# A change to a kernel

A Trainium2 kernel in Tile for eight cores. Each change is traced through the code before it is run; then its result is given, and at the end why.

## The inputs

From the reference program:

~~~python
D_MODEL = 1024
BATCH = 1
SEQ = 256
DEPTH = 2
HEAD_DIM = 64
HEADS_PER_GROUP = 4
ATTN_GROUPS = ((128, 1), (512, 4), (2048, 16))
N_GROUPS = len(ATTN_GROUPS)
ATTN_HEADS = HEADS_PER_GROUP * N_GROUPS
QKV_W = ATTN_HEADS * HEAD_DIM
ATTN_OUT_W = HEADS_PER_GROUP * HEAD_DIM
CONV_W = D_MODEL
CONV_K = 31
D_FF = 2816
ROPE_THETA = 10000.0
EPS = 1e-6
N_BRANCH = 2
N_IN = 3 * QKV_W + 2 * CONV_W + N_BRANCH * D_MODEL
SPLITS = (QKV_W, 2 * QKV_W, 3 * QKV_W, 3 * QKV_W + 2 * CONV_W)
N_MOD = 9
NEG_INF = -1e30
kernel_name = "hybrid_dilated_attn_conformer_conv_macaron"
_drawn_inputs = setup_float32
def setup_float32(seed: int = 0) -> dict:
    key = jax.random.key(0)
    ks = jax.random.split(key, 20)
    f32 = jnp.float32
    nrm = lambda k, shape, scale: (jax.random.normal(k, shape, f32) * scale)
    return {
        "x": nrm(ks[0], (BATCH, SEQ, D_MODEL), 1.0),
        "c": nrm(ks[1], (BATCH, D_MODEL), 1.0),
        "ada_w": nrm(ks[2], (DEPTH, D_MODEL, N_MOD * D_MODEL), 0.5 * D_MODEL ** -0.5),
        "ada_b": nrm(ks[3], (DEPTH, N_MOD * D_MODEL), 0.02),
        "norm_g": 1.0 + nrm(ks[4], (DEPTH, 3, D_MODEL), 0.02),
        "ffn_wg": nrm(ks[5], (DEPTH, 2, D_MODEL, D_FF), D_MODEL ** -0.5),
        "ffn_wu": nrm(ks[6], (DEPTH, 2, D_MODEL, D_FF), D_MODEL ** -0.5),
        "ffn_wd": nrm(ks[7], (DEPTH, 2, D_FF, D_MODEL), D_FF ** -0.5),
        "w_in": nrm(ks[8], (DEPTH, D_MODEL, N_IN), D_MODEL ** -0.5),
        "attn_wo": nrm(ks[9], (DEPTH, ATTN_OUT_W, D_MODEL), ATTN_OUT_W ** -0.5),
        "conv_w": nrm(ks[10], (DEPTH, CONV_K, CONV_W), CONV_K ** -0.5),
        "conv_b": nrm(ks[11], (DEPTH, CONV_W), 0.02),
        "conv_ln_g": 1.0 + nrm(ks[12], (DEPTH, CONV_W), 0.02),
        "conv_ln_b": nrm(ks[13], (DEPTH, CONV_W), 0.02),
        "conv_wo": nrm(ks[14], (DEPTH, CONV_W, D_MODEL), CONV_W ** -0.5),
        "w_out": nrm(ks[15], (DEPTH, D_MODEL, D_MODEL), D_MODEL ** -0.5),
        "final_g": 1.0 + nrm(ks[16], (D_MODEL,), 0.02),
    }
def setup_float32(seed=0):
    import zlib
    import numpy as np
    out = dict(_drawn_inputs(seed))
    spreads = {}
    factors = {'ada_b': 2.75,
     'norm_g': 7.876,
     'conv_b': 29.986,
     'conv_ln_g': 57.306,
     'conv_ln_b': 51.159,
     'final_g': 8.21}
    for name, (base, spread) in spreads.items():
        noise = np.random.default_rng([zlib.crc32(name.encode()), seed]).standard_normal(out[name].shape)
        drawn = base * np.exp(spread * noise) if base else spread * noise
        out[name] = __import__('jax').numpy.asarray(drawn.astype(out[name].dtype))
    for name, factor in factors.items():
        out[name] = (out[name] * factor).astype(out[name].dtype)
    return out
def setup_inputs():
    return {k: jnp.asarray(v).astype(jnp.bfloat16) for k, v in setup_float32(0).items()}
~~~

## The kernel

This version passes the check below. Parts that the changes do not touch are left out, as marked.

~~~python
from contextlib import ExitStack
import heapq
import numpy as np
import ml_dtypes
import concourse.bass as bass
from concourse import mybir
BF = mybir.dt.bfloat16
F32 = mybir.dt.float32
HF = mybir.dt.float16
I32 = mybir.dt.int32
ALU = mybir.AluOpType
ACTF = mybir.ActivationFunctionType
AX = mybir.AxisListType
RG = [list(range(8))]
DEPTH = 2
D = 1024
EPS = 1e-6
NCH = 2
PART_OF_GATE = (1, 2, 2)
FILL = 0.9
TC = 128
TL = 16
KT = 8
FW = [128, 128, 96]
MAGIC = 1595932672.0
RS0, RS1, RS2 = 3.1702726378772197, -2.6554011322111015, 0.663144764791419
class Order:
    def __init__(self, slots, idle):
        self.heap, self.n, self.now = [], 0, 0.0
        self.free, self.at, self.parked = {}, {}, {}
        self.slots, self.taken, self.done, self.queue = slots, {}, {}, {}
        self.idle = idle
    def push(self, t, gen, value=None):
        self.n += 1
        heapq.heappush(self.heap, (t, self.n, gen, value))
    def spawn(self, gen, wait=0.0):
        self.push(self.now + wait, gen)
    def set(self, event):
        self.at[event] = self.now
        for gen in self.parked.pop(event, ()):
            self.push(self.now, gen)
    def hold(self, eng, time):
        self.free[eng] = max(self.now, self.free.get(eng, 0.0)) + time
    def slot_free(self, tag):
        k = self.taken.get(tag, 0) - self.slots[tag]
        return k < 0 or k in self.done.setdefault(tag, set())
    def take(self, tag):
        k = self.taken.get(tag, 0)
        self.taken[tag] = k + 1
        return k
    def give(self, tag, k):
        self.done.setdefault(tag, set()).add(k)
        while self.queue.get(tag) and self.slot_free(tag):
            self.push(self.now, self.queue[tag].pop(0), self.take(tag))
# ... lines 55 to 83 left out
def input_shard_spec():
    A = ("core_a", "core_b", "hbm")
# ... lines 86 to 99 left out
def _consts():
# ... lines 101 to 113 left out
    cos = np.tile(np.cos(ang), (4, 1))
    sin = np.tile(np.sin(ang), (4, 1))
    rope = np.concatenate([cos, sin], axis=1).astype(np.float32)
# ... lines 117 to 125 left out
def kernel(tc, ins, outs):
# ... lines 127 to 134 left out
    with ExitStack() as ctx, tc.sbuf_pool(name="wts", bufs=1) as wp, tc.sbuf_pool(name="work", bufs=2) as sp, \
            tc.psum_pool(name="ps", bufs=1) as ps:
        def nm(p):
            cnt[0] += 1
            return f"{p}_{cnt[0]}"
        def W(tag, shape, dt=BF, bufs=1):
            return wp.tile(shape, dt, name=nm(tag), tag=tag, bufs=bufs)
        def S(tag, shape, dt=HF, bufs=1):
            return sp.tile(shape, dt, name=nm(tag), tag=tag, bufs=bufs)
        PB = {"A": 4, "D": 2, "M": 2}
        def P(tag, shape, dt=F32):
            return ps.tile(shape, dt, name=nm("ps" + tag), tag="ps" + tag, bufs=PB[tag])
        hist = []
        nout = [3]
        def small(o, i):
            nc.scalar.dma_start(out=o, in_=i)
        def load(o, i, paced=True):
            b = nc.sync.dma_start(out=o, in_=i)
            if paced:
                if len(hist) >= nout[0]:
                    tc.add_manual_dep(
                        b.ins, hist[-nout[0]].ins.name,
                        mybir.DependencyInfo(mybir.DependencyClass.Sync, mybir.DependencyReason.DATA),
                        reason="pace loads")
                hist.append(b)
            return b
        def free(o, i):
            load(o, i, paced=False)
# ... lines 163 to 170 left out
        PARTS = ((0, 16), (16, 40), (40, 72))
        ada_t = {}
        def load_ada(l, part, n0, n1):
            lo, hi = PARTS[part][0] * 128, PARTS[part][1] * 128
            if (l, part) not in ada_t:
                ada_t[l, part] = W(f"ada{part}", [128, hi - lo])
            t = ada_t[l, part]
            for a in range(n0 * 128, n1 * 128, 1024):
                load(t[:, a - lo:a - lo + 1024], ins["ada_w"][l, :, a:a + 1024])
        ffn_t = {}
        def load_gu(l, i):
            wg = W("wg", [128, KT, 352], bufs=3)
            wu = W("wu", [128, KT, 352], bufs=3)
            ffn_t[l, i] = [wg, wu, None]
            for t, n in ((wg, "ffn_wg"), (wu, "ffn_wu")):
                v = ins[n][l, i].rearrange("(k p) f -> p k f", p=128)
                for k0, k1 in ((0, 3), (3, 6), (6, 8)):
                    load(t[:, k0:k1, :], v[:, k0:k1, :])
        def load_wd(l, i):
            wd = W("wd", [128, 3, D], bufs=3)
            ffn_t[l, i][2] = wd
            for k in range(2):
                load(wd[:, k, :], ins["ffn_wd"][l, i, k * 128:(k + 1) * 128, :])
            load(wd[0:96, 2, :], ins["ffn_wd"][l, i, 256:352, :])
        vec_t = {}
        def load_vec(l, q):
            va = S("vecA", [96, 128], BF, bufs=2)
            q(va[0:72, :], ins["ada_b"][l].rearrange("(t p) -> t p", p=128))
            q(va[72:96, :], ins["norm_g"][l].rearrange("i (t p) -> (i t) p", p=128))
            vec_t[l] = [va, None, None]
        def load_vec2(l):
            vb = S("vecB", [41, 128], BF, bufs=2)
            free(vb[0:31, :], ins["conv_w"][l])
            free(vb[31:32, :], ins["conv_ln_g"][l:l + 1, :])
            free(vb[32:33, :], ins["conv_ln_b"][l:l + 1, :])
            free(vb[33:41, :], ins["final_g"][:].rearrange("(t p) -> t p", p=128))
            br = S("vecC", [1, 128], BF, bufs=2)
            free(br[:], ins["conv_b"][l:l + 1, :])
            vec_t[l][1:] = [vb, br]
        mix_t = {}
# ... lines 211 to 235 left out
        nc.vector.tensor_copy(ident_h[:], ident)
        wrm = W("wrm", [128, 512], HF)
        nc.vector.memset(wrm[:], 0.5)
        qzs = []
        for c in range(NCH):
            t = W(f"qz{c}", [128, 2, TC], HF)
            nc.vector.memset(t[:], 0.0)
            qzs.append(t)
        recv = {}
        for c in range(NCH):
            recv["h", c] = S(f"hT{c}", [128, 8, KT, TL])
            recv["r", c] = S(f"rcv{c}", [128, 8, KT, TL])
            recv["s", c] = S(f"sT{c}", [128, 8, TC])
            recv["o", c] = S(f"oT{c}", [128, 8, TC])
            recv["st", c] = S(f"ste{c}", [128, 8, 2], F32)
            recv["ml", c] = S(f"mle{c}", [128, 8, 4], F32)
            recv["f", c] = S(f"fo{c}", [128, KT, 128], BF)
        for p, (n0, n1) in enumerate(PARTS):
            recv["ada", p] = S(f"ade{p}", [128, 8, n1 - n0], F32)
        NSEM = 2 * len(PARTS) + DEPTH * NCH * 10 + NCH
        cc = ctx.enter_context(tc.collective(
            replica_groups=RG, shared_outs=[t[:] for t in recv.values()], sems=NSEM))
        used = [0]
        def exchange(key, i, **pat):
            o = recv[key][:]
            sem = cc.sems[used[0]]
            used[0] += 1
            inc = cc.remote_dma_broadcast_einops(o, i, remote_sem=sem, **pat)
            cc.wait_inc(sem, inc, acquire=[o])
            return recv[key]
        load_vec(0, small)
        load_ada(0, 0, 0, 16)
        for c in range(NCH):
            free(xr[c * TL:(c + 1) * TL, :], ins["x"][0, bass.ds(pid * TL + c * TC, TL), :])
        load_gu(0, 0)
        load_ada(0, 1, 16, 24)
        load_wd(0, 0)
        load_vec2(0)
        load_ada(0, 1, 24, 40)
        rope = W("rope", [128, 512], F32)
        load(rope[:], rope_d[:, :])
        masks = W("masks", [128, 384])
        load(masks[:], mask_d[bass.ds(hsel // 2, 1)].rearrange("o p f -> (o p) f"))
# ... lines 279 to 294 left out
        ET = mybir.EngineType
# ... lines 296 to 302 left out
        V, A_, T = nc.vector, nc.scalar, nc.tensor
        HOP = 0.13
        MM = 0.06
        SEND = 2.1
        TINY = 1.25
        od = Order(PB, None)
        xs, mod, vA, vB, diag, st = {}, {}, {}, {}, {}, {}
        def bc_t(v):
            return v.unsqueeze(2).to_broadcast([128, KT, TL])
        def warm():
            gap = yield ("gap",)
            n = min(int((gap - 0.35) * FILL / 0.24), 12)
            if n > 0 and od.slot_free("A") and not od.queue.get("A"):
                k = od.take("A")
                t = P("A", [128, 512])
                for _ in range(n):
                    T.matmul(t[:], lhsT=ident_h[:], rhs=wrm[:], start=True, stop=True)
                od.give("A", k)
        def rsqrt(v, n, tag):
            y0 = S(tag + "y0", [128, n], I32)
            V.tensor_scalar(y0[:], v.bitcast(I32), -0.5, MAGIC, ALU.mult, ALU.add)
            y = y0[:].bitcast(F32)
            yield ("dve", 0.08, HOP)
            t = S(tag + "t", [128, n], F32)
            V.tensor_tensor(t[:], y, v, ALU.mult)
            yield ("dve", 0.08, HOP)
            a = S(tag + "a", [128, n], F32)
            V.tensor_tensor(a[:], t[:], y, ALU.mult)
            yield ("dve", 0.08, HOP)
            b = S(tag + "b", [128, n], F32)
            V.scalar_tensor_tensor(b[:], a[:], RS1, a[:], ALU.add, ALU.mult)
            yield ("dve", 0.08, HOP)
            z = S(tag + "z", [128, n], F32)
            V.scalar_tensor_tensor(z[:], b[:], RS0, y, ALU.add, ALU.mult)
            yield ("dve", 0.08, HOP)
            return z[:]
        def ada(l, part, early=None):
            n0, n1 = PARTS[part]
            n = n1 - n0
            k = yield ("slot", "A")
            pt = P("A", [128, n])
            w = ada_t[l, part]
            for t in range(n):
                T.matmul(pt[:, t:t + 1], lhsT=w[:, t * 128:(t + 1) * 128], rhs=sc[:], start=True, stop=True)
            yield ("pe", 0.026 * n, HOP)
            loc = S(f"adl{part}", [128, n], F32)
            V.tensor_copy(loc[:], pt[:])
            od.give("A", k)
            yield ("dve", 0.1, HOP)
            exchange(("ada", part), loc[:], repeat="R p f -> S p R f")
            yield (None, 0.0, TINY)
            yield ("on", ("vA", l))
            red = S(f"adr{part}", [128, n], F32)
            V.tensor_reduce(red[:], recv["ada", part][:].rearrange("p r t -> p t r"), AX.X, ALU.add)
            yield ("dve", 0.3, HOP)
            m = S(f"mod{part}", [128, n], F32, bufs=2)
            V.tensor_tensor(m[:], red[:], vA[l][:, n0:n1], ALU.add)
            yield ("dve", 0.1, HOP)
            for j in range(n0 // 8, n1 // 8):
                src = m[:, j * 8 - n0:j * 8 - n0 + 8]
                i, kind = j // 3, j % 3
                if kind == 0:
                    mod[l, i, "B"] = src
                elif kind == 1:
                    a = S(f"A{i}", [128, KT], F32, bufs=2)
                    V.scalar_tensor_tensor(a[:], src, 1.0, vA[l][:, 72 + i * 8:80 + i * 8], ALU.add, ALU.mult)
                    mod[l, i, "A"] = a[:]
                else:
                    a = S(f"G{i}", [128, KT], F32, bufs=2)
                    V.tensor_scalar(a[:], src, 0.5 if i == 1 else 8.0, None, ALU.mult)
                    mod[l, i, "G"] = a[:]
            yield ("dve", 0.08 * (n // 8), HOP)
            od.set(("mod", l, part))
        def vecs(l):
            k = yield ("slot", "M")
            pa = P("M", [128, 96], BF)
            T.transpose(pa[:], vec_t[l][0][:], ident[0:96, 0:96])
            yield ("pe", 0.1, HOP)
            a = W("vA", [128, 96], F32, bufs=2)
            V.tensor_copy(a[:, 0:72], pa[:, 0:72])
            V.tensor_scalar(a[:, 72:96], pa[:, 72:96], 32.0 * RS2, None, ALU.mult)
            vA[l] = a
            od.give("M", k)
            od.set(("vA", l))
            yield ("dve", 0.2, 0.0)
        def vecs2(l):
            k = yield ("slot", "M")
            pb = P("M", [128, 41], BF)
            T.transpose(pb[:], vec_t[l][1][:], ident[0:41, 0:41])
            yield ("pe", 0.1, HOP)
            hb = W("vH", [128, 41], F32, bufs=2)
            V.tensor_scalar(hb[:], pb[:], 0.5, None, ALU.mult)
            od.give("M", k)
            vB[l] = hb
            diag[l] = W("diag", [128, 31, 128], bufs=2)
            yield ("dve", 0.1, HOP)
            for j in range(31):
                V.tensor_scalar(diag[l][:, j, :], ident, vB[l][:, j:j + 1], None, ALU.mult)
                yield ("dve", 0.09, 0.12)
            od.set(("diag", l))
        def rstd(c):
            sq = S(f"sq{c}", [128, KT, TL], BF)
            A_.activation(sq[:], xs[c][:], ACTF.Square)
            yield ("act", 0.2, HOP)
            k = yield ("slot", "M")
            ms = P("M", [128, TL])
            T.matmul(ms[:], lhsT=epsr, rhs=ones_bf[0:2, 0:TL], start=True, stop=False)
            for j in range(KT):
                T.matmul(ms[:], lhsT=ones_bf[:], rhs=sq[:, j, :], start=False, stop=j == KT - 1)
            yield ("pe", 0.2, HOP)
            r = yield from rsqrt(ms[:], TL, f"n{c}")
            od.give("M", k)
            return r
        def norm(l, i, c):
            yield ("on", ("mod", l, i))
            xa = S(f"xa{c}", [128, KT, TL], F32)
            V.tensor_tensor(xa[:], xs[c][:], bc_t(mod[l, i, "A"]), ALU.mult)
            od.hold("dve", 0.2)
            r = yield from rstd(c)
            h1 = S(f"h1{c}", [128, KT, TL], F32)
            V.tensor_tensor(h1[:], xa[:], r.unsqueeze(1).to_broadcast([128, KT, TL]), ALU.mult)
            yield ("dve", 0.2, HOP)
            h = S(f"hl{c}", [128, KT, TL])
            V.tensor_tensor(h[:], h1[:], bc_t(mod[l, i, "B"]), ALU.add)
            yield ("dve", 0.2, HOP)
            exchange(("h", c), h[:], repeat="R p k t -> S p R k t")
            yield (None, 0.0, SEND)
        def final(c):
            yield ("on", ("diag", DEPTH - 1))
            fg = S(f"fg{c}", [128, KT], F32)
            V.tensor_scalar(fg[:], vB[DEPTH - 1][:, 33:41], 64.0 * RS2, None, ALU.mult)
            xa = S(f"xa{c}", [128, KT, TL], F32)
            V.tensor_tensor(xa[:], xs[c][:], bc_t(fg[:]), ALU.mult)
            od.hold("dve", 0.3)
            r = yield from rstd(c)
            h = S(f"hf{c}", [128, KT, TL])
            V.tensor_tensor(h[:], xa[:], r.unsqueeze(1).to_broadcast([128, KT, TL]), ALU.mult)
            yield ("dve", 0.2, HOP)
            k = yield ("slot", "M")
            fp = P("M", [128, 128], HF)
            T.transpose(fp[:], h[:].rearrange("p k t -> p (k t)"), ident_h[:])
            yield ("pe", 0.1, HOP)
            fl = S(f"fl{c}", [128, 128], BF)
            A_.copy(fl[:], fp[:])
            od.give("M", k)
            yield ("act", 0.16, HOP)
            fo = exchange(("f", c), fl[:], repeat="R (k t) d -> S (R t) k d", sizes=dict(k=KT, t=TL))
            nc.sync.dma_start(out=out[0, c * TC:(c + 1) * TC, :], in_=fo[:].rearrange("p k d -> p (k d)"))
        def send_partial(Dp, ks, c):
            snd = S(f"snd{c}", [128, 8, KT, TL])
            v = snd[:].rearrange("p s d t -> p d s t")
            for h, eng in enumerate((A_.copy, V.tensor_copy)):
                eng(v[:, 4 * h:4 * h + 4], Dp[h][:].rearrange("p d (s t) -> p d s t", t=TL))
                od.give("D", ks[h])
            od.hold("act", 0.48)
            yield ("dve", 0.6, HOP)
            exchange(("r", c), snd[:], rearrange="R p S k t -> S p R k t")
            yield (None, 0.0, SEND)
        def update(l, i, c):
            rcv = recv["r", c]
            yield ("on", ("mod", l, PART_OF_GATE[i]))
            k = yield ("slot", "M")
            yield from warm()
            sm = P("M", [128, KT, TL])
            for r in range(8):
                T.matmul(sm[:], lhsT=ident_h[:], rhs=rcv[:, r], start=r == 0, stop=r == 7)
            yield ("pe", 8 * MM, HOP)
            t = S(f"rt{c}", [128, KT, TL], F32)
            V.tensor_tensor(t[:], sm[:], bc_t(mod[l, i, "G"]), ALU.mult)
            od.give("M", k)
            yield ("dve", 0.2, HOP)
            xn = S(f"x{c}", [128, KT, TL], F32, bufs=2)
            V.tensor_tensor(xn[:], t[:], xs[c][:], ALU.add)
            xs[c] = xn
            yield ("dve", 0.2, HOP)
        def swish(z, k, f, fw, a, c, event):
            th = S(f"th{c}", [128, TC], F32, bufs=2)
            A_.activation(th[0:fw], z[0:fw, 0, :], ACTF.Tanh, scale=0.5)
            yield ("act", 0.2, HOP)
            b = S(f"sg{c}", [128, TC], F32, bufs=2)
            V.scalar_tensor_tensor(b[0:fw], th[0:fw], 1.0, z[0:fw, 0, :], ALU.add, ALU.mult)
            yield ("dve", 0.2, HOP)
            V.scalar_tensor_tensor(a[0:fw, f, :], b[0:fw], 1.0 / 32, z[0:fw, 1, :], ALU.mult, ALU.mult)
            od.give("A", k)
            yield ("dve", 0.2, HOP)
            od.set(event)
        def ffn(l, i, c):
            wg, wu, wd = ffn_t[l, i]
            hT = recv["h", c]
            a = S(f"act{c}", [128, 3, TC])
            for f, fw in enumerate(FW):
                k = yield ("slot", "A")
                yield from warm()
                z = P("A", [128, 2, TC])
                for j, w in enumerate((wg, wu)):
                    for kk in range(KT):
                        T.matmul(z[0:fw, j, :], lhsT=w[:, kk, f * 128:f * 128 + fw], rhs=hT[:, :, kk, :],
                                 start=kk == 0, stop=kk == KT - 1)
                yield ("pe", 16 * MM, 0.0)
                od.spawn(swish(z, k, f, fw, a, c, ("act", l, i, c, f)), HOP)
            ks = []
            for _ in range(2):
                ks.append((yield ("slot", "D")))
            Dp = [P("D", [128, 4, TC]) for _ in range(2)]
            for f, fw in enumerate(FW):
                yield ("on", ("act", l, i, c, f))
                for d in range(KT):
                    T.matmul(Dp[d // 4][:, d % 4, :], lhsT=wd[0:fw, f, d * 128:(d + 1) * 128], rhs=a[0:fw, f, :],
                             start=f == 0 and d % 4 == 0, stop=f == 2 and d % 4 == 3)
                yield ("pe", 8 * MM, 0.0)
            yield (None, 0.0, HOP)
            yield from send_partial(Dp, ks, c)
        def proj(o, w, hT):
            for k in range(KT):
                T.matmul(o, lhsT=w[:, k, :], rhs=hT[:, :, k, :], start=k == 0, stop=k == KT - 1)
        def conv(l, c):
            w, cbuf, hT = mix_t[l], st[l]["cbuf"], recv["h", c]
            k = yield ("slot", "A")
            zc = P("A", [128, 2, TC])
            proj(zc[:, 1, :], w["g"], hT)
            proj(zc[:, 0, :], w["a"], hT)
            yield ("pe", 16 * MM, HOP)
            th = S(f"cth{c}", [128, TC], F32)
            A_.activation(th[:], zc[:, 1, :], ACTF.Tanh, scale=0.5)
            yield ("act", 0.16, HOP)
            V.scalar_tensor_tensor(cbuf[:, 30 + c * TC:30 + (c + 1) * TC], th[:], 1.0, zc[:, 0, :], ALU.add, ALU.mult)
            od.give("A", k)
            yield ("dve", 0.2, HOP)
            od.set(("cbuf", l, c))
            yield ("on", ("cbuf", l, 0))
            yield ("on", ("diag", l))
            k = yield ("slot", "A")
            cp = P("A", [128, TC])
            T.matmul(cp[:], lhsT=ones_bf[0:1, :], rhs=vec_t[l][2][:], start=True, stop=False)
            for k0, k1 in ((0, 11), (11, 21), (21, 31)):
                for j in range(k0, k1):
                    T.matmul(cp[:], lhsT=cbuf[:, c * TC + j:c * TC + j + TC], rhs=diag[l][:, j, :],
                             start=False, stop=j == 30)
                yield ("pe", (k1 - k0) * MM, 0.0 if k1 < 31 else HOP)
            sl = S(f"stl{c}", [128, 2], F32)
            yb = S(f"yb{c}", [128, TC])
# ... lines 544 to 551 left out
            V.tensor_reduce(sm[:], recv["st", c][:].rearrange("p r t -> p t r"), AX.X, ALU.add)
# ... lines 553 to 580 left out
            yield ("dve", 0.32, HOP)
            th = S(f"lnt{c}", [128, TC], F32)
            A_.activation(th[:], zh[:], ACTF.Tanh)
            yield ("act", 0.2, HOP)
            s = S(f"lno{c}", [128, TC])
            V.scalar_tensor_tensor(s[:], th[:], 1.0, zh[:], ALU.add, ALU.mult)
            yield ("dve", 0.2, HOP)
            exchange(("s", c), s[:], repeat="R p f -> S p R f")
            yield (None, 0.0, SEND)
            od.set(("s", l, c))
        def gates(l, c):
            w, hT = mix_t[l], recv["h", c]
            k = yield ("slot", "A")
            z = P("A", [128, 2, TC])
            proj(z[:, 0, :], w["ga"], hT)
            yield ("pe", 8 * MM, 0.0)
            proj(z[:, 1, :], w["gc"], hT)
            yield ("pe", 8 * MM, HOP)
            tg = S(f"tg{c}", [128, 2, TC], F32)
            A_.activation(tg[:], z[:], ACTF.Tanh, scale=0.5)
            od.give("A", k)
            yield ("act", 0.26, HOP)
            st["tg", c] = tg
            od.set(("tg", l, c))
        def coef(l, c, ml):
            sel = recv["ml", c][:, 0:6, :].rearrange("p (g e) v -> p g e v", e=2)[:, :, bass.ds(par, 1), :].rearrange(
                "p g e v -> p g (e v)")
            M = S(f"aM{c}", [128, 2], F32)
            V.tensor_reduce(M[:], sel[:, :, 0:2].rearrange("p g v -> p v g"), AX.X, ALU.max)
            yield ("dve", 0.08, HOP)
            dm = S(f"adm{c}", [128, 4, 2], F32)
            V.tensor_tensor(dm[:, 0:3, :], sel[:, :, 0:2], M[:].unsqueeze(1).to_broadcast([128, 3, 2]), ALU.subtract)
            V.tensor_tensor(dm[:, 3, :], ml[:, 0:2], M[:], ALU.subtract)
            yield ("dve", 0.15, HOP)
# ... lines 615 to 620 left out
            Z = S(f"aZ{c}", [128, 2], F32)
# ... lines 622 to 626 left out
            cf = S(f"acf{c}", [128, 2], F32)
            V.tensor_tensor(cf[:], rz[:], ew[:, 3, :], ALU.mult)
            yield ("dve", 0.08, HOP)
            st["cf", c] = cf
            od.set(("cf", l, c))
        def mix(l, c):
            w, hT = mix_t[l], recv["h", c]
            if c == 0:
                cbuf = S("cbuf", [128, 30 + 256])
                V.memset(cbuf[:, 0:30], 0.0)
                st[l] = dict(cbuf=cbuf, kT=S("kT", [128, 256]), v=S("v", [128, 2, 128]))
            kT, v, qz, nk = st[l]["kT"], st[l]["v"], qzs[c], c + 1
            k = yield ("slot", "A")
            yield from warm()
            z = P("A", [128, 2, TC])
            proj(z[:, 0, :], w["q"], hT)
            proj(z[:, 1, :], w["k"], hT)
            yield ("pe", 16 * MM, 0.0)
            od.spawn(conv(l, c))
            yield (None, 0.0, HOP)
            qk = S(f"qk{c}", [128, 2, 2, TC])
            tb = rope[:].rearrange("p (s t) -> p s t", s=2)
            for s_ in range(2):
                V.tensor_tensor(
                    qk[:, s_], z[:, 0:2, :],
                    tb[:, s_, c * TC:(c + 1) * TC].unsqueeze(1).to_broadcast([128, 2, TC]), ALU.mult)
            od.give("A", k)
            yield ("dve", 0.67, 0.0)
            k = yield ("slot", "A")
            zv = P("A", [128, TC])
            proj(zv[:], w["v"], hT)
            yield ("pe", 8 * MM, 0.0)
            km = yield ("slot", "M")
            rp = P("M", [128, 2, TC])
            T.matmul(rp[:], lhsT=ident, rhs=qk[:, 0], start=True, stop=False)
            T.matmul(rp[:], lhsT=pm, rhs=qk[:, 1], start=False, stop=True)
            yield ("pe", 4 * MM, 0.0)
            vT = S(f"vT{c}", [128, TC])
            A_.copy(vT[:], zv[:])
            od.give("A", k)
            yield ("act", 0.16, 0.0)
            for h in range(2):
                A_.copy(qz[h * 64:(h + 1) * 64, h, :], rp[h * 64:(h + 1) * 64, 0, :])
            A_.copy(kT[:, c * TC:(c + 1) * TC], rp[:, 1, :])
            od.give("M", km)
            yield ("act", 0.48, HOP)
            od.set(("k", l, c))
            yield ("on", ("k", l, 0))
            ks = yield ("slot", "A")
            sc_ = P("A", [128, 2, nk * TC])
            mk = masks[:, 0:128] if c == 0 else masks[:, 128:384]
            for h in range(2):
                T.matmul(sc_[:, h, :], lhsT=ident, rhs=mk, start=True, stop=False)
                T.matmul(sc_[:, h, :], lhsT=qz[:, h, :], rhs=kT[:, 0:nk * TC], start=False, stop=True)
            yield ("pe", 4 * nk * MM, HOP)
            od.spawn(gates(l, c), 0.3)
            ml = S(f"ml{c}", [128, 4], F32)
# ... lines 684 to 736 left out
            od.give("M", k)
            yield ("act", 0.16, HOP)
            exchange(("o", c), oo[:], repeat="R p f -> S p R f")
            yield (None, 0.0, SEND)
            yield ("on", ("s", l, c))
            yield ("on", ("tg", l, c))
            k = yield ("slot", "A")
            yield from warm()
            yp = P("A", [128, 2, TC])
            oT, sT, tg = recv["o", c], recv["s", c], st["tg", c]
            for r in range(6):
                T.matmul(yp[:, 0, :], lhsT=w["awo"][:, r % 2, :], rhs=oT[:, r, :], start=r == 0, stop=r == 5)
            for r in range(8):
                T.matmul(yp[:, 1, :], lhsT=w["cwo"][:, r, :], rhs=sT[:, r, :], start=r == 0, stop=r == 7)
            yield ("pe", 14 * MM, HOP)
            y2 = S(f"y2{c}", [128, 2, TC], F32)
            for j in range(2):
                V.scalar_tensor_tensor(y2[:, j, :], tg[:, j, :], 1.0, yp[:, j, :], ALU.add, ALU.mult)
            od.give("A", k)
            yield ("dve", 0.4, HOP)
            y = S(f"y{c}", [128, TC])
            V.tensor_tensor(y[:], y2[:, 0, :], y2[:, 1, :], ALU.add)
            yield ("dve", 0.2, HOP)
            ks = []
            for _ in range(2):
                ks.append((yield ("slot", "D")))
            Dp = [P("D", [128, 4, TC]) for _ in range(2)]
            for d in range(KT):
                T.matmul(Dp[d // 4][:, d % 4, :], lhsT=w["wout"][:, d * 128:(d + 1) * 128], rhs=y[:], start=True, stop=True)
            yield ("pe", KT * MM, HOP)
            od.set(("mixed", l, c))
            yield from send_partial(Dp, ks, c)
        def chunk(c):
            yield from norm(0, 0, c)
            for l in range(DEPTH):
                for i in range(3):
                    if i == 1:
                        yield from mix(l, c)
                    else:
                        yield from ffn(l, i // 2, c)
                        od.set(("ffn", l, i, c))
                    yield from update(l, i, c)
                    if i < 2:
                        yield from norm(l, i + 1, c)
                    elif l + 1 < DEPTH:
                        yield from norm(l + 1, 0, c)
                    else:
                        yield from final(c)
        def begin():
            od.spawn(ada(0, 0))
            k = yield ("slot", "M")
            xp = P("M", [128, KT, 32], BF)
            for j in range(KT):
                T.transpose(xp[:, j, :], xr[:, j * 128:(j + 1) * 128], ident[0:32, 0:32])
            yield ("pe", 0.3, HOP)
            for c in range(NCH):
                xs[c] = S(f"x{c}", [128, KT, TL], F32, bufs=2)
                V.tensor_copy(xs[c][:], xp[:, :, c * TL:(c + 1) * TL])
            od.give("M", k)
            yield ("dve", 0.4, HOP)
            od.spawn(vecs(0))
            for c in range(NCH):
                od.spawn(chunk(c), 6.0 * c)
        def after(event, gen, wait=0.0):
            yield ("on", event)
            yield (None, 0.0, wait)
            yield from gen
        od.spawn(begin())
        od.spawn(after(("act", 0, 0, 0, 2), ada(0, 1)))
        od.spawn(after(("ffn", 0, 0, 0), vecs2(0), 0.8))
        od.spawn(after(("cbuf", 0, 1), ada(0, 2)))
        for l in range(1, DEPTH):
            od.spawn(after(("mixed", l - 1, 0), vecs(l), 0.3))
            od.spawn(after(("mixed", l - 1, 0), vecs2(l), 0.6))
            od.spawn(after(("mixed", l - 1, 1), ada(l, 0)))
            od.spawn(after(("ffn", l - 1, 2, 0), ada(l, 1)))
            od.spawn(after(("ffn", l - 1, 2, 1), ada(l, 2)))
        od.run()
~~~

## The check

Each version is built for the chip and then run in the instruction-level simulator with its race detector on. The run must end, and the outputs must be finite and agree with the reference within bounds. A version can fail by a data race, a semaphore race, a deadlock, NaN or inf, wrong values, a read of memory that it has not written, or a refusal by the build. The simulator fills memory that was never written with NaN and refuses most reads of bytes that still belong to an earlier tile. Tile gives a tile its slot at its first write; tiles of one tag take their slots in the order in which the code first writes them, while other ready work may be reordered; a deadlock over slots is found when the kernel is built. The race detector takes semaphore waits and drains, with what follows from them, as order. Queue order serves between TensorE's matmuls and transposes, except in the row-tile case below; on another engine it does not order a compute instruction's write after an earlier compute instruction's read, whatever the distance. It also counts as data races, when nothing orders them, two engines on one PSUM bank and 32-partition quadrant, reads included; two matmuls from different row tiles of one tiling mode into one bank and quadrant; and two Pool instructions in which different Q7 cores both read or both write the same 16 partitions, the cores being counted from each operand's start partition. A wait on an engine's compute instruction covers its earlier compute instructions. Most reads of SBUF or PSUM bytes last written under another tensor's name are refused, padding included.

## Change 1, to the kernel above

~~~diff
--- before.py
+++ after.py
@@ -24,6 +24,7 @@
 FW = [128, 128, 96]
 MAGIC = 1595932672.0
 RS0, RS1, RS2 = 3.1702726378772197, -2.6554011322111015, 0.663144764791419
+SPLIT = {(l, i) for l in range(2) for i in range(3)} - {(0, 0)}
 class Order:
     def __init__(self, slots, idle):
         self.heap, self.n, self.now = [], 0, 0.0
@@ -249,20 +250,21 @@
             recv["o", c] = S(f"oT{c}", [128, 8, TC])
             recv["st", c] = S(f"ste{c}", [128, 8, 2], F32)
             recv["ml", c] = S(f"mle{c}", [128, 8, 4], F32)
-            recv["f", c] = S(f"fo{c}", [128, KT, 128], BF)
+            recv["n", c] = S(f"nre{c}", [128, 8, 48])
+        outT = [recv["h", c][:].rearrange("p r k t -> p r (k t)").bitcast(BF) for c in range(NCH)]
         for p, (n0, n1) in enumerate(PARTS):
             recv["ada", p] = S(f"ade{p}", [128, 8, n1 - n0], F32)
-        NSEM = 2 * len(PARTS) + DEPTH * NCH * 10 + NCH
+        NSEM = 2 * len(PARTS) + DEPTH * NCH * 10 + NCH + len(SPLIT) * NCH
         cc = ctx.enter_context(tc.collective(
             replica_groups=RG, shared_outs=[t[:] for t in recv.values()], sems=NSEM))
         used = [0]
         def exchange(key, i, **pat):
-            o = recv[key][:]
+            o = outT[key[1]] if key[0] == "f" else recv[key][:]
             sem = cc.sems[used[0]]
             used[0] += 1
             inc = cc.remote_dma_broadcast_einops(o, i, remote_sem=sem, **pat)
             cc.wait_inc(sem, inc, acquire=[o])
-            return recv[key]
+            return o
         load_vec(0, small)
         load_ada(0, 0, 0, 16)
         for c in range(NCH):
@@ -400,7 +402,7 @@
                 V.tensor_scalar(diag[l][:, j, :], ident, vB[l][:, j:j + 1], None, ALU.mult)
                 yield ("dve", 0.09, 0.12)
             od.set(("diag", l))
-        def rstd(c):
+        def msq(c):
             sq = S(f"sq{c}", [128, KT, TL], BF)
             A_.activation(sq[:], xs[c][:], ACTF.Square)
             yield ("act", 0.2, HOP)
@@ -410,15 +412,19 @@
             for j in range(KT):
                 T.matmul(ms[:], lhsT=ones_bf[:], rhs=sq[:, j, :], start=False, stop=j == KT - 1)
             yield ("pe", 0.2, HOP)
-            r = yield from rsqrt(ms[:], TL, f"n{c}")
-            od.give("M", k)
-            return r
+            return ms, k
+        def keep(c, s):
+            q = S(f"qi{c}", [128, TL], F32)
+            V.reciprocal(q[:], s)
+            st["s", c], st["q", c] = s, q[:]
         def norm(l, i, c):
             yield ("on", ("mod", l, i))
             xa = S(f"xa{c}", [128, KT, TL], F32)
             V.tensor_tensor(xa[:], xs[c][:], bc_t(mod[l, i, "A"]), ALU.mult)
             od.hold("dve", 0.2)
-            r = yield from rstd(c)
+            ms, k = yield from msq(c)
+            r = yield from rsqrt(ms[:], TL, f"n{c}")
+            od.give("M", k)
             h1 = S(f"h1{c}", [128, KT, TL], F32)
             V.tensor_tensor(h1[:], xa[:], r.unsqueeze(1).to_broadcast([128, KT, TL]), ALU.mult)
             yield ("dve", 0.2, HOP)
@@ -426,7 +432,91 @@
             V.tensor_tensor(h[:], h1[:], bc_t(mod[l, i, "B"]), ALU.add)
             yield ("dve", 0.2, HOP)
             exchange(("h", c), h[:], repeat="R p k t -> S p R k t")
+            keep(c, r)
+            od.spawn(prep(l, i, c))
             yield (None, 0.0, SEND)
+        def after_norm(l, i):
+            return (l, i + 1) if i < 2 else (l + 1, 0)
+        def prep(l, i, c):
+            n = after_norm(l, i)
+            if n not in SPLIT:
+                return
+            yield ("on", ("mod",) + n)
+            yield ("on", ("mod", l, PART_OF_GATE[i]))
+            As = S(f"As{c}", [128, KT, TL], F32)
+            V.tensor_tensor(As[:], bc_t(mod[n + ("A",)]), st["s", c].unsqueeze(1).to_broadcast([128, KT, TL]), ALU.mult)
+            yield ("dve", 0.2, HOP)
+            GAs = S(f"GAs{c}", [128, KT, TL], F32)
+            V.tensor_tensor(GAs[:], As[:], bc_t(mod[l, i, "G"]), ALU.mult)
+            yield ("dve", 0.2, HOP)
+            xAs = S(f"xAs{c}", [128, KT, TL], F32)
+            V.tensor_tensor(xAs[:], As[:], xs[c][:], ALU.mult)
+            yield ("dve", 0.2, HOP)
+            st["GAs", c], st["xAs", c] = GAs, xAs
+            od.set(("prep", l, i, c))
+        def rescale(l, i, c):
+            ms, k = yield from msq(c)
+            v, s, q = ms[:], st["s", c], st["q", c]
+            y0 = S(f"ry{c}", [128, TL], I32)
+            V.tensor_scalar(y0[:], v.bitcast(I32), -0.5, MAGIC, ALU.mult, ALU.add)
+            y = y0[:].bitcast(F32)
+            yield ("dve", 0.08, HOP)
+            t = S(f"rt_{c}", [128, TL], F32)
+            V.tensor_tensor(t[:], y, v, ALU.mult)
+            od.give("M", k)
+            yq = S(f"ryq{c}", [128, TL], F32)
+            V.tensor_tensor(yq[:], y, q, ALU.mult)
+            yield ("dve", 0.1, HOP)
+            a = S(f"ra{c}", [128, TL], F32)
+            V.tensor_tensor(a[:], t[:], y, ALU.mult)
+            ts = S(f"rs{c}", [128, TL], F32)
+            V.scalar_tensor_tensor(ts[:], t[:], RS2 * RS2, s, ALU.mult, ALU.mult)
+            yield ("dve", 0.1, HOP)
+            b = S(f"rb{c}", [128, TL], F32)
+            V.scalar_tensor_tensor(b[:], a[:], RS1, a[:], ALU.add, ALU.mult)
+            yield ("dve", 0.08, HOP)
+            pk = S(f"pk{c}", [128, 48])
+            V.scalar_tensor_tensor(pk[:, 0:32].bitcast(F32), b[:], RS0, yq[:], ALU.add, ALU.mult)
+            V.scalar_tensor_tensor(pk[:, 32:48], b[:], RS0, ts[:], ALU.add, ALU.mult)
+            yield ("dve", 0.12, HOP)
+            exchange(("n", c), pk[:], repeat="R p f -> S p R f")
+            z = S(f"rz{c}", [128, TL], F32, bufs=2)
+            V.scalar_tensor_tensor(z[:], b[:], RS0, y, ALU.add, ALU.mult)
+            keep(c, z[:])
+            yield (None, 0.0, TINY)
+            od.set(("rho", l, i, c))
+            yield ("dve", 0.2, 0.0)
+            yield from prep(l, i, c)
+        def rho(c, n):
+            return recv["n", c][:].bitcast(F32)[:, :, 0:TL].unsqueeze(1).to_broadcast([128, n, 8, TL])
+        def irho(c):
+            return recv["n", c][0:1, :, 32:48]
+        def tok(x):
+            return x.rearrange("p n (r t) -> p n r t", t=TL)
+        row = {}
+        def rows(l, i, ws):
+            yield ("on", ("mod", l, i))
+            n = ws[0][:].shape[2]
+            b = S("rowB", [128, KT], bufs=2)
+            V.tensor_copy(b[:], mod[l, i, "B"])
+            rw = S(f"row{n}", [1, len(ws), n])
+            row[l, i] = rw
+            yield ("dve", 0.06, HOP)
+            g = 512 // n
+            for j0 in range(0, len(ws), g):
+                part = ws[j0:j0 + g]
+                k = yield ("slot", "M")
+                t = P("M", [128, 512])
+                for j, w in enumerate(part):
+                    for kk in range(KT):
+                        T.matmul(t[0:1, j * n:(j + 1) * n], lhsT=b[:, kk:kk + 1], rhs=w[:, kk, :],
+                                 start=j == 0 and kk == 0, stop=j == len(part) - 1 and kk == KT - 1)
+                    yield ("pe", KT * MM * n / 128, 0.0)
+                yield (None, 0.0, HOP)
+                A_.copy(rw[0:1, j0:j0 + len(part), :], t[0:1, 0:len(part) * n].rearrange("p (j n) -> p j n", n=n))
+                od.give("M", k)
+                yield ("act", 0.2 + len(part) * n / 960, HOP)
+            od.set(("row", l, i))
         def final(c):
             yield ("on", ("diag", DEPTH - 1))
             fg = S(f"fg{c}", [128, KT], F32)
@@ -434,7 +524,9 @@
             xa = S(f"xa{c}", [128, KT, TL], F32)
             V.tensor_tensor(xa[:], xs[c][:], bc_t(fg[:]), ALU.mult)
             od.hold("dve", 0.3)
-            r = yield from rstd(c)
+            ms, k = yield from msq(c)
+            r = yield from rsqrt(ms[:], TL, f"n{c}")
+            od.give("M", k)
             h = S(f"hf{c}", [128, KT, TL])
             V.tensor_tensor(h[:], xa[:], r.unsqueeze(1).to_broadcast([128, KT, TL]), ALU.mult)
             yield ("dve", 0.2, HOP)
@@ -447,7 +539,7 @@
             od.give("M", k)
             yield ("act", 0.16, HOP)
             fo = exchange(("f", c), fl[:], repeat="R (k t) d -> S (R t) k d", sizes=dict(k=KT, t=TL))
-            nc.sync.dma_start(out=out[0, c * TC:(c + 1) * TC, :], in_=fo[:].rearrange("p k d -> p (k d)"))
+            nc.sync.dma_start(out=out[0, c * TC:(c + 1) * TC, :], in_=fo.rearrange("p k d -> p (k d)"))
         def send_partial(Dp, ks, c):
             snd = S(f"snd{c}", [128, 8, KT, TL])
             v = snd[:].rearrange("p s d t -> p d s t")
@@ -467,29 +559,66 @@
             for r in range(8):
                 T.matmul(sm[:], lhsT=ident_h[:], rhs=rcv[:, r], start=r == 0, stop=r == 7)
             yield ("pe", 8 * MM, HOP)
+            n = after_norm(l, i)
+            if n in SPLIT:
+                yield ("on", ("prep", l, i, c))
+                t2 = S(f"ru{c}", [128, KT, TL], F32)
+                V.tensor_tensor(t2[:], sm[:], st["GAs", c][:], ALU.mult)
+                yield ("dve", 0.2, 0.0)
             t = S(f"rt{c}", [128, KT, TL], F32)
             V.tensor_tensor(t[:], sm[:], bc_t(mod[l, i, "G"]), ALU.mult)
             od.give("M", k)
-            yield ("dve", 0.2, HOP)
+            yield ("dve", 0.2, 0.0 if n in SPLIT else HOP)
+            if n in SPLIT:
+                h = S(f"hl{c}", [128, KT, TL])
+                V.tensor_tensor(h[:], t2[:], st["xAs", c][:], ALU.add)
+                yield ("dve", 0.2, 0.0)
             xn = S(f"x{c}", [128, KT, TL], F32, bufs=2)
             V.tensor_tensor(xn[:], t[:], xs[c][:], ALU.add)
             xs[c] = xn
-            yield ("dve", 0.2, HOP)
-        def swish(z, k, f, fw, a, c, event):
-            th = S(f"th{c}", [128, TC], F32, bufs=2)
-            A_.activation(th[0:fw], z[0:fw, 0, :], ACTF.Tanh, scale=0.5)
-            yield ("act", 0.2, HOP)
-            b = S(f"sg{c}", [128, TC], F32, bufs=2)
-            V.scalar_tensor_tensor(b[0:fw], th[0:fw], 1.0, z[0:fw, 0, :], ALU.add, ALU.mult)
-            yield ("dve", 0.2, HOP)
-            V.scalar_tensor_tensor(a[0:fw, f, :], b[0:fw], 1.0 / 32, z[0:fw, 1, :], ALU.mult, ALU.mult)
-            od.give("A", k)
+            if n in SPLIT:
+                exchange(("h", c), h[:], repeat="R p k t -> S p R k t")
+                od.hold("dve", 0.2)
+                yield (None, 0.0, HOP)
+                od.spawn(rescale(*n, c), 0.2)
+                yield (None, 0.0, SEND)
+            else:
+                yield ("dve", 0.2, HOP)
+        def swish(l, i, z, k, f, fw, a, c, event):
+            n = (l, 2 * i)
+            if n in SPLIT:
+                yield ("on", ("row",) + n)
+                yield ("on", ("rho",) + n + (c,))
+                for j in range(2):
+                    T.matmul(z[0:fw, j, :], lhsT=row[n][0:1, j, f * 128:f * 128 + fw], rhs=irho(c), start=False, stop=j == 1)
+                yield ("pe", 2 * MM, HOP)
+                gu = S(f"gu{c}", [128, 2, TC], F32, bufs=2)
+                V.tensor_tensor(tok(gu[0:fw]), tok(z[0:fw]), rho(c, 2)[0:fw], ALU.mult)
+                od.give("A", k)
+                yield ("dve", 0.33, HOP)
+                m = S(f"gm{c}", [128, TC], F32, bufs=2)
+                V.scalar_tensor_tensor(m[0:fw], gu[0:fw, 0, :], 1.0 / 32, gu[0:fw, 1, :], ALU.mult, ALU.mult)
+                od.hold("dve", 0.2)
+                th = S(f"th{c}", [128, TC], F32, bufs=2)
+                A_.activation(th[0:fw], gu[0:fw, 0, :], ACTF.Tanh, scale=0.5)
+                yield ("act", 0.2, HOP)
+                V.scalar_tensor_tensor(a[0:fw, f, :], th[0:fw], 1.0, m[0:fw], ALU.add, ALU.mult)
+            else:
+                th = S(f"th{c}", [128, TC], F32, bufs=2)
+                A_.activation(th[0:fw], z[0:fw, 0, :], ACTF.Tanh, scale=0.5)
+                yield ("act", 0.2, HOP)
+                b = S(f"sg{c}", [128, TC], F32, bufs=2)
+                V.scalar_tensor_tensor(b[0:fw], th[0:fw], 1.0, z[0:fw, 0, :], ALU.add, ALU.mult)
+                yield ("dve", 0.2, HOP)
+                V.scalar_tensor_tensor(a[0:fw, f, :], b[0:fw], 1.0 / 32, z[0:fw, 1, :], ALU.mult, ALU.mult)
+                od.give("A", k)
             yield ("dve", 0.2, HOP)
             od.set(event)
         def ffn(l, i, c):
             wg, wu, wd = ffn_t[l, i]
             hT = recv["h", c]
             a = S(f"act{c}", [128, 3, TC])
+            split = (l, 2 * i) in SPLIT
             for f, fw in enumerate(FW):
                 k = yield ("slot", "A")
                 yield from warm()
@@ -497,9 +626,9 @@
                 for j, w in enumerate((wg, wu)):
                     for kk in range(KT):
                         T.matmul(z[0:fw, j, :], lhsT=w[:, kk, f * 128:f * 128 + fw], rhs=hT[:, :, kk, :],
-                                 start=kk == 0, stop=kk == KT - 1)
+                                 start=j == 0 and kk == 0, stop=j == 1 and kk == KT - 1 and not split)
                 yield ("pe", 16 * MM, 0.0)
-                od.spawn(swish(z, k, f, fw, a, c, ("act", l, i, c, f)), HOP)
+                od.spawn(swish(l, i, z, k, f, fw, a, c, ("act", l, i, c, f)), 0.0 if split else HOP)
             ks = []
             for _ in range(2):
                 ks.append((yield ("slot", "D")))
@@ -512,21 +641,42 @@
                 yield ("pe", 8 * MM, 0.0)
             yield (None, 0.0, HOP)
             yield from send_partial(Dp, ks, c)
-        def proj(o, w, hT):
-            for k in range(KT):
-                T.matmul(o, lhsT=w[:, k, :], rhs=hT[:, :, k, :], start=k == 0, stop=k == KT - 1)
+        MIXED = ("q", "k", "g", "a", "v", "ga", "gc")
+        def proj(z, ws, l, hT):
+            for j, n in enumerate(ws):
+                for k in range(KT):
+                    T.matmul(z[:, j, :], lhsT=mix_t[l][n][:, k, :], rhs=hT[:, :, k, :], start=j == 0 and k == 0,
+                             stop=(l, 1) not in SPLIT and j == len(ws) - 1 and k == KT - 1)
+        def shift(z, ws, l, c):
+            if (l, 1) in SPLIT:
+                yield ("on", ("row", l, 1))
+                yield ("on", ("rho", l, 1, c))
+                for j, n in enumerate(ws):
+                    T.matmul(z[:, j, :], lhsT=row[l, 1][0:1, MIXED.index(n), :], rhs=irho(c),
+                             start=False, stop=j == len(ws) - 1)
+                yield ("pe", len(ws) * MM, HOP)
+            else:
+                yield (None, 0.0, HOP)
         def conv(l, c):
             w, cbuf, hT = mix_t[l], st[l]["cbuf"], recv["h", c]
             k = yield ("slot", "A")
             zc = P("A", [128, 2, TC])
-            proj(zc[:, 1, :], w["g"], hT)
-            proj(zc[:, 0, :], w["a"], hT)
-            yield ("pe", 16 * MM, HOP)
+            proj(zc, ("a", "g"), l, hT)
+            yield ("pe", 16 * MM, 0.0)
+            yield from shift(zc, ("a", "g"), l, c)
+            if (l, 1) in SPLIT:
+                ag = S(f"gu{c}", [128, 2, TC], F32, bufs=2)
+                V.tensor_tensor(tok(ag[:]), tok(zc[:]), rho(c, 2), ALU.mult)
+                od.give("A", k)
+                yield ("dve", 0.33, HOP)
+            else:
+                ag = zc
             th = S(f"cth{c}", [128, TC], F32)
-            A_.activation(th[:], zc[:, 1, :], ACTF.Tanh, scale=0.5)
+            A_.activation(th[:], ag[:, 1, :], ACTF.Tanh, scale=0.5)
             yield ("act", 0.16, HOP)
-            V.scalar_tensor_tensor(cbuf[:, 30 + c * TC:30 + (c + 1) * TC], th[:], 1.0, zc[:, 0, :], ALU.add, ALU.mult)
-            od.give("A", k)
+            V.scalar_tensor_tensor(cbuf[:, 30 + c * TC:30 + (c + 1) * TC], th[:], 1.0, ag[:, 0, :], ALU.add, ALU.mult)
+            if (l, 1) not in SPLIT:
+                od.give("A", k)
             yield ("dve", 0.2, HOP)
             od.set(("cbuf", l, c))
             yield ("on", ("cbuf", l, 0))
@@ -592,13 +742,18 @@
             w, hT = mix_t[l], recv["h", c]
             k = yield ("slot", "A")
             z = P("A", [128, 2, TC])
-            proj(z[:, 0, :], w["ga"], hT)
-            yield ("pe", 8 * MM, 0.0)
-            proj(z[:, 1, :], w["gc"], hT)
-            yield ("pe", 8 * MM, HOP)
+            proj(z, ("ga", "gc"), l, hT)
+            yield ("pe", 16 * MM, 0.0)
+            yield from shift(z, ("ga", "gc"), l, c)
             tg = S(f"tg{c}", [128, 2, TC], F32)
-            A_.activation(tg[:], z[:], ACTF.Tanh, scale=0.5)
-            od.give("A", k)
+            if (l, 1) in SPLIT:
+                V.tensor_tensor(tok(tg[:]), tok(z[:]), rho(c, 2), ALU.mult)
+                od.give("A", k)
+                yield ("dve", 0.33, HOP)
+                A_.activation(tg[:], tg[:], ACTF.Tanh, scale=0.5)
+            else:
+                A_.activation(tg[:], z[:], ACTF.Tanh, scale=0.5)
+                od.give("A", k)
             yield ("act", 0.26, HOP)
             st["tg", c] = tg
             od.set(("tg", l, c))
@@ -638,33 +793,43 @@
             kT, v, qz, nk = st[l]["kT"], st[l]["v"], qzs[c], c + 1
             k = yield ("slot", "A")
             yield from warm()
+            split = (l, 1) in SPLIT
+            if split and c == 0:
+                od.spawn(rows(l, 1, [w[n] for n in MIXED]))
             z = P("A", [128, 2, TC])
-            proj(z[:, 0, :], w["q"], hT)
-            proj(z[:, 1, :], w["k"], hT)
+            proj(z, "qk", l, hT)
             yield ("pe", 16 * MM, 0.0)
             od.spawn(conv(l, c))
-            yield (None, 0.0, HOP)
+            yield from shift(z, "qk", l, c)
             qk = S(f"qk{c}", [128, 2, 2, TC])
-            tb = rope[:].rearrange("p (s t) -> p s t", s=2)
+            tb = rope[:].rearrange("p (s t) -> p s t", s=2)[:, :, c * TC:(c + 1) * TC]
+            if split:
+                rt = S(f"gu{c}", [128, 2, TC], F32, bufs=2)
+                V.tensor_tensor(tok(rt[:]), tok(tb), rho(c, 2), ALU.mult)
+                od.hold("dve", 0.33)
+                tb = rt[:]
             for s_ in range(2):
-                V.tensor_tensor(
-                    qk[:, s_], z[:, 0:2, :],
-                    tb[:, s_, c * TC:(c + 1) * TC].unsqueeze(1).to_broadcast([128, 2, TC]), ALU.mult)
+                V.tensor_tensor(qk[:, s_], z[:], tb[:, s_].unsqueeze(1).to_broadcast([128, 2, TC]), ALU.mult)
             od.give("A", k)
             yield ("dve", 0.67, 0.0)
             k = yield ("slot", "A")
-            zv = P("A", [128, TC])
-            proj(zv[:], w["v"], hT)
+            zv = P("A", [128, 1, TC])
+            proj(zv, "v", l, hT)
             yield ("pe", 8 * MM, 0.0)
+            yield from shift(zv, "v", l, c)
             km = yield ("slot", "M")
             rp = P("M", [128, 2, TC])
             T.matmul(rp[:], lhsT=ident, rhs=qk[:, 0], start=True, stop=False)
             T.matmul(rp[:], lhsT=pm, rhs=qk[:, 1], start=False, stop=True)
             yield ("pe", 4 * MM, 0.0)
             vT = S(f"vT{c}", [128, TC])
-            A_.copy(vT[:], zv[:])
+            if split:
+                V.tensor_tensor(tok(vT[:].unsqueeze(1)), tok(zv[:]), rho(c, 1), ALU.mult)
+                od.hold("dve", 0.2)
+            else:
+                A_.copy(vT[:], zv[:, 0, :])
+                od.hold("act", 0.16)
             od.give("A", k)
-            yield ("act", 0.16, 0.0)
             for h in range(2):
                 A_.copy(qz[h * 64:(h + 1) * 64, h, :], rp[h * 64:(h + 1) * 64, 0, :])
             A_.copy(kT[:, c * TC:(c + 1) * TC], rp[:, 1, :])
@@ -749,7 +914,7 @@
             for r in range(8):
                 T.matmul(yp[:, 1, :], lhsT=w["cwo"][:, r, :], rhs=sT[:, r, :], start=r == 0, stop=r == 7)
             yield ("pe", 14 * MM, HOP)
-            y2 = S(f"y2{c}", [128, 2, TC], F32)
+            y2 = S(f"gu{c}", [128, 2, TC], F32, bufs=2)
             for j in range(2):
                 V.scalar_tensor_tensor(y2[:, j, :], tg[:, j, :], 1.0, yp[:, j, :], ALU.add, ALU.mult)
             od.give("A", k)
@@ -776,12 +941,10 @@
                         yield from ffn(l, i // 2, c)
                         od.set(("ffn", l, i, c))
                     yield from update(l, i, c)
-                    if i < 2:
-                        yield from norm(l, i + 1, c)
-                    elif l + 1 < DEPTH:
-                        yield from norm(l + 1, 0, c)
-                    else:
+                    if after_norm(l, i)[0] == DEPTH:
                         yield from final(c)
+                    elif after_norm(l, i) not in SPLIT:
+                        yield from norm(*after_norm(l, i), c)
         def begin():
             od.spawn(ada(0, 0))
             k = yield ("slot", "M")
@@ -805,6 +968,9 @@
         od.spawn(after(("act", 0, 0, 0, 2), ada(0, 1)))
         od.spawn(after(("ffn", 0, 0, 0), vecs2(0), 0.8))
         od.spawn(after(("cbuf", 0, 1), ada(0, 2)))
+        for l, i, e in ((0, 2, ("mixed", 0, 0)), (1, 0, ("ffn", 0, 2, 0)), (1, 2, ("mixed", 1, 0))):
+            if (l, i) in SPLIT:
+                od.spawn(after(e, rows(l, i, ffn_t[l, i // 2][0:2])))
         for l in range(1, DEPTH):
             od.spawn(after(("mixed", l - 1, 0), vecs(l), 0.3))
             od.spawn(after(("mixed", l - 1, 0), vecs2(l), 0.6))
~~~

### Trace

1. The hunks in order, without judgement.
 - `SPLIT`: five pairs, all but (0,0).
 - `recv["n",c]`, [128,8,48] fp16, replaces `fo`. `outT` views `recv["h",c]` as bf16 [128,8,128]. `NSEM` grows by 10, and `exchange` sends "f" to `outT`.
 - `rstd` becomes `msq`, with the rsqrt and `give("M")` moved to the callers. `keep` is new and writes tag `qi`.
 - New `prep` (As, GAs, xAs), `rescale` (tags ry, rt_, ryq, ra, rs, rb, pk, rz) and `rows` (rowB, row128, row352, psM).
 - `update` forms and exchanges h itself.
 - `swish`, `ffn`, `proj`, `shift`, `conv`, `gates` and `mix` add a K=1 matmul and scale by rho. Tag `gu` is shared and `y2` moves into it.
 - `chunk` skips `norm` for SPLIT stages, and three `rows` are spawned at the end.

2. Algebra. `update` sends t2 + xAs = sm·G·A·s + A·s·x = A·s·x_new, s being the previous norm's z. The wanted value is A·z_new·x_new + B, which is rho·h' + B with rho = z_new/s. `pk[:,0:32]` holds (b+RS0)·y·q with q = 1/s, which is rho. As RS2·z approximates v^-0.5, 1/z = RS2²·v·z. `ts` = t·RS2²·s with t = y·v, so `pk[:,32:48]` = s/z_new = 1/rho. Hence rho·(Wᵀh' + (BᵀW)/rho) is right. The RS2 factor stays inside A, through `32.0 * RS2`. Magnitudes are near those of the old h, so fp16 holds them.

3. Shapes. `recv["n"]` viewed as fp32 is [128,8,24], and 0:16 is fp16 columns 0:32. `irho` takes 32:48, giving [1,8,16] = 128 tokens ordered (r t), as in `hT[:, :, kk, :]`. `tok` gives [p,n,8,16], three free dims, matching `rho(c,n)`. In `swish` only z is in PSUM, so there is one PSUM tensor input. `"qk"` iterates as q, k, and `zv` is [128,1,128].

4. PSUM bits. Is j=1 wrong without its own start? `start=j == 0 and kk == 0` clears the bank over the written quadrants once. The Trainium skill (PSUM) says a later group with disjoint columns finds its bits clear and overwrites. z is 1 KiB of one bank. For fw=96 the quadrants are 0 to 2 for both j. The K=1 matmul then adds to set bits. In `rows`, n=128 gives g=4: parts of 4 and 3, 512 and 384 columns. n=352 gives g=1. Both stay within a bank, and only partition 0 is read back. K=1 mixed with K=128 in a bank already occurs in `cp[:]`, whose first matmul uses `ones_bf[0:1, :]`; the flags are sound.

5. Semaphores. h per chunk: one from `norm`, five from `update`, six as before. n per chunk: five `rescale`, ten in all, as `len(SPLIT) * NCH` adds. Each exchange has its own semaphore, so no wait has two sources.

6. Can a peer overwrite `hT`, `recv["n"]` or `outT` while it is read? A core sends h after `sm`, which sums r from all eight cores. Each r follows that core's Dp, fed by every z, hence every hT read. n readers are `gu`, `ag`, `rt`, `vT`, `tg` and the K=1 matmuls; all feed a or y and so r. `rescale` follows `xn`, after that r. The final "f" write into the h tile follows r of (1,2), which follows the last hT reads. `(R t) k d` fills [128,8,128] wholly before the output DMA reads it, in the same tensor. Those writes are ordered.

7. Old values of s, q and x. `ts` and `yq` read the old s and q before `keep` rebinds them; `rz` has two buffers, and qi's new write follows `yq`. `xAs` is emitted before `prep` is set, and `update` rebinds `xs[c]` only after that event. For (1,2), `prep` returns, since (2,0) is not in SPLIT, and `update` takes the plain path into `final`.

8. Event cycles. `update` holds an M slot while it waits on `prep`. `prep` comes after `rescale` gave its M, and otherwise waits on mods. For update(0,2,0) it needs mod(1,0), from `ada(1,0)` after ("mixed",0,1), plus vecs(1). Chunk 1 cannot hold the other M permanently: its printed uses return it without needing chunk 0's next stage. `swish` holds up to three A slots awaiting row and rho; these need only M, because the mods were met by `prep` before h was sent. No cycle in the printed code; the scheduler's `run` is left out.

9. Tag `gu`, two buffers, three swishes awake together: gu2 may be emitted before m0 and th0. gu2 then awaits gu0's release, but m0 and th0 need only gu0 and older gm and th slots, so they can go ahead as other ready work, unless a line left out fixes VectorE's order. No cycle, if that reordering is open.

10. Tag `row352` has one buffer. rows(1,0) starts after ("ffn",0,2,0) and mod(1,0), while chunk 1 may still have reads of row[0,2] to come. Its `A_.copy(rw...)` waits for those reads, keeping its M tile. This would lock if rescale(0,2,1) came later in psM, since both rows tiles could stand before `msq`. By the printed estimates chunk 0's ffn ends about 7.8 after its start (compute, partial and SEND). With the 6.0 lag, chunk 1's h was sent before that and its `msq` and rho are already emitted, so the pending swish reads need no later M tile. The lag after `mix` cannot be computed exactly with lines of `mix` and `run` left out; an exposure remains, not a shown failure. rows(1,2) starts at ("mixed",1,0), a whole mix later, and is safer.

11. Writers before reads. `row[n]` is fully copied (all j) before ("row",...) is set. `pk` columns 0:48 are all written before the send. `ffn_t[l, i // 2][0:2]` is read when `rows` is spawned; the later load calls are left out, so nothing is claimed about them. `pk` carries fp32 bits in an fp16 tile; the low halves may look like fp16 NaN, but only a transfer reads them as such and the arithmetic read of them is bitcast to fp32. `tg` in place on ScalarE uses equal addresses.

12. Space: As, GAs, xAs, ru, gm and gu add some KiB, while `fo` returns 4 KiB and y2 2 KiB. The total cannot be formed from the printed lines.

13. Weighing: arithmetic, flags, semaphore count and peer ordering all close. The riskiest new access is the peers' write into `recv["n"]`, closed by `T.matmul(sm[:], lhsT=ident_h[:], rhs=rcv[:, r], ...)` needing every core's r before the next rescale. The remaining risk is a slot deadlock through `row352` and psM, which depends on the emission order. The forecast is a pass.

Verdict before the run: it passes the check (chance of passing: 73 in 100).

### Result

The version produced NaN or inf.

~~~text
concourse.bass_interp.WorkerFailure: Worker process crashed during simulation: 4 (exit code 1), 5 (exit code 1), 6 (exit code 1), 8 (exit code 1)
Worker 4 raised bass_rust.NonfiniteError: pk0_162_732 has 256 nan elements, 4.166666666666666%
(The other workers' errors are in this exception's `raised`, and on stderr.)
~~~

## Trying a fix

Worker 4 reports 256 NaN in `pk0_162_732`, 4.1667% of 6144 elements, the fp16 count of `[128, 48]`. The `ones_bf` matmul gives each token one value on all partitions, so 256 is likely two whole columns. `pk[:, 0:32].bitcast(F32)` puts fp32 rho in an fp16 tile. A low half whose bits 10 to 14 are all ones, with a nonzero fraction, is an fp16 NaN. The `exchange` of `pk[:]` reads it as fp16; step 11 saw the pattern but took that transfer as harmless. The repair can give the carrier a dtype in which both payloads are finite: fp32 does, since the upper of two finite fp16 values never fills an fp32 exponent. Source and `recv["n", c]` both need it. `outT` needs nothing: only bf16 values of enormous size look nonfinite as fp16.

~~~diff
--- before.py
+++ after.py
@@ -251,5 +251,5 @@
             recv["st", c] = S(f"ste{c}", [128, 8, 2], F32)
             recv["ml", c] = S(f"mle{c}", [128, 8, 4], F32)
-            recv["n", c] = S(f"nre{c}", [128, 8, 48])
+            recv["n", c] = S(f"nre{c}", [128, 8, 24], F32)
         outT = [recv["h", c][:].rearrange("p r k t -> p r (k t)").bitcast(BF) for c in range(NCH)]
         for p, (n0, n1) in enumerate(PARTS):
@@ -476,7 +476,7 @@
             V.scalar_tensor_tensor(b[:], a[:], RS1, a[:], ALU.add, ALU.mult)
             yield ("dve", 0.08, HOP)
-            pk = S(f"pk{c}", [128, 48])
-            V.scalar_tensor_tensor(pk[:, 0:32].bitcast(F32), b[:], RS0, yq[:], ALU.add, ALU.mult)
-            V.scalar_tensor_tensor(pk[:, 32:48], b[:], RS0, ts[:], ALU.add, ALU.mult)
+            pk = S(f"pk{c}", [128, 24], F32)
+            V.scalar_tensor_tensor(pk[:, 0:TL], b[:], RS0, yq[:], ALU.add, ALU.mult)
+            V.scalar_tensor_tensor(pk[:].bitcast(HF)[:, 32:48], b[:], RS0, ts[:], ALU.add, ALU.mult)
             yield ("dve", 0.12, HOP)
             exchange(("n", c), pk[:], repeat="R p f -> S p R f")
@@ -489,7 +489,7 @@
             yield from prep(l, i, c)
         def rho(c, n):
-            return recv["n", c][:].bitcast(F32)[:, :, 0:TL].unsqueeze(1).to_broadcast([128, n, 8, TL])
+            return recv["n", c][:, :, 0:TL].unsqueeze(1).to_broadcast([128, n, 8, TL])
         def irho(c):
-            return recv["n", c][0:1, :, 32:48]
+            return recv["n", c][:].bitcast(HF)[0:1, :, 32:48]
         def tok(x):
             return x.rearrange("p n (r t) -> p n r t", t=TL)
~~~

The transfer now reads 16 finite fp32 values and eight words made of finite fp16 pairs, so no false NaN is left, and the receiver reads the same bytes. Space, semaphore count and writers are unchanged. New is a bitcast from a 4-byte to a 2-byte dtype, the reverse of the old one. The first run stopped early, so the value bounds and a late race remain untested. A pass is more likely than not. Chance of passing: 77 in 100.

The patched version passed the check.

The run confirms that the wider carrier satisfies the check. It settles neither the slots of `row352` in general nor the hunks singly, and the patched version was not run on a chip. The patch only quiets the check: the bytes sent and the arithmetic are as before. It gives up no overlap and no part of the change. Two exchanges, each in its payload's own dtype, could serve too, for more semaphores.

## Why change 1 failed

Bytes that pass through a tile can be tested for finiteness under the dtype by which the tile is accessed, even where an instruction only moves them; the message's element count shows this. Before the change every printed exchange carried values of the tile's own dtype, so its bits were numbers. Only the simulator's check objects: the exchange moves bytes and the arithmetic reads them through their true dtype, so the same bytes should do no harm on a chip (not run).

The trace in hindsight. Step 11 went wrong. It met the fault, "the low halves may look like fp16 NaN", and closed it with "only a transfer reads them as such". That assumed without checking that a transfer's read is not tested for finiteness. The stated check counts NaN as a failure and offers no exemption for bytes moved under another dtype. A rough estimate of the odds would have shown the danger: about one bit pattern in 32 has those five bits set, and sixteen tokens per send, on eight cores and over ten sends, make a hit nearly certain.

Step 13 then left this out of the weighing and named `row352` with psM as the remaining risk. The patched version leaves that tag alone and passed, so that exposure did not become a failure there. The algebra of step 2 also stands in it.

To carry over. When a change puts bytes of one dtype into a tile of another through a bitcast and an instruction then reads or moves them, ask whether they are finite under the dtype of that access. Here fp32 is such a dtype for both payloads, so declaring the tile fp32 and bitcasting the fp16 part avoids the false NaN.
